# A change to a kernel

A Trainium2 kernel in raw Bass. Each change is traced through the code before it is run; then its result is given, and at the end why.

## The inputs

From the reference program:

~~~python
D_MODEL = 2048
BATCH = 1
SEQ = 512
DEPTH = 1
DEC_BATCH = 8
DEC_SEQ = 1
PAST_LEN = 4096
PAGE_SIZE = 128
ATT_HD = 64
ATT_HEADS_PER_GROUP = 8
DIL_PAIRS = ((128, 1), (512, 4), (2048, 16))
N_DIL = len(DIL_PAIRS)
ATT_WIDTH = N_DIL * ATT_HEADS_PER_GROUP * ATT_HD
QBLK = 128
CHUNK = 128
GM_HEADS = 4
GM_HD = 128
GM_WIDTH = GM_HEADS * GM_HD
MIX_WIDTH = ATT_WIDTH + GM_WIDTH
IN_WIDTH = 3 * ATT_WIDTH + 2 * GM_WIDTH
N_KEYS = 128
N_EXPERTS = N_KEYS * N_KEYS
PEER_HEADS = 8
PEER_DKEY = 256
PEER_TOPK = 16
PEER_TOK_BLOCK = 128
EPS = 1e-6
kernel_name = "hybrid_dilattn_gmlp_peer_decoder_step"
_drawn_inputs = setup_inputs
def setup_inputs(seed: int = 0) -> dict:
    key = jax.random.key(seed)
    ks = jax.random.split(key, 22)
    D = D_MODEL
    def nrm(k, shape, s):
        return jax.random.normal(k, shape, jnp.float32) * s
    nbuf = [min(w, PAST_LEN) for w, _ in DIL_PAIRS]
    return {
        "x_prompt": nrm(ks[0], (BATCH, SEQ, D), 1.0),
        "x_sample": nrm(ks[1], (DEC_BATCH, DEC_SEQ, D), 1.0),
        "c_prompt": nrm(ks[2], (BATCH, D), 1.0),
        "c_sample": nrm(ks[3], (DEC_BATCH, D), 1.0),
        "cache_kv_dil1": nrm(ks[4], (DEPTH, DEC_BATCH, nbuf[0], 2, ATT_HEADS_PER_GROUP, ATT_HD), 1.0),
        "cache_kv_dil4": nrm(ks[5], (DEPTH, DEC_BATCH, nbuf[1], 2, ATT_HEADS_PER_GROUP, ATT_HD), 1.0),
        "cache_kv_dil16": nrm(ks[6], (DEPTH, DEC_BATCH, nbuf[2], 2, ATT_HEADS_PER_GROUP, ATT_HD), 1.0),
        "w_ada": nrm(ks[7], (DEPTH, D, 6 * D), 0.5 * D ** -0.5),
        "b_ada": nrm(ks[8], (DEPTH, 6 * D), 0.02),
        "norm_g": 1.0 + nrm(ks[9], (DEPTH, 4, D), 0.05),
        "w_in": nrm(ks[10], (DEPTH, D, IN_WIDTH), D ** -0.5),
        "gm_ln_g": 1.0 + nrm(ks[11], (DEPTH, GM_HEADS, GM_HD), 0.05),
        "gm_ln_b": nrm(ks[12], (DEPTH, GM_HEADS, GM_HD), 0.02),
        "w_s": nrm(ks[13], (DEPTH, GM_HEADS, CHUNK, CHUNK), CHUNK ** -0.5),
        "b_s": 1.0 + nrm(ks[14], (DEPTH, GM_HEADS, CHUNK), 0.1),
        "w_out": nrm(ks[15], (DEPTH, MIX_WIDTH, D), MIX_WIDTH ** -0.5),
        "w_q": nrm(ks[16], (DEPTH, D, PEER_HEADS * PEER_DKEY), D ** -0.5),
        "sub_keys": nrm(ks[17], (DEPTH, 2, N_KEYS, PEER_DKEY // 2), (PEER_DKEY // 2) ** -0.5),
        "expert_u": nrm(ks[18], (DEPTH, N_EXPERTS, D), D ** -0.5),
        "expert_v": nrm(ks[19], (DEPTH, N_EXPERTS, D), 1.0),
    }
def setup_inputs(seed=0):
    import zlib
    import numpy as np
    out = dict(_drawn_inputs(seed))
    spreads = {}
    factors = {'gm_ln_b': 2.871}
    for name, (base, spread) in spreads.items():
        noise = np.random.default_rng([zlib.crc32(name.encode()), seed]).standard_normal(out[name].shape)
        drawn = base * np.exp(spread * noise) if base else spread * noise
        out[name] = __import__('jax').numpy.asarray(drawn.astype(out[name].dtype))
    for name, factor in factors.items():
        out[name] = (out[name] * factor).astype(out[name].dtype)
    return out
~~~

## The kernel

This version passes the check below. Parts that the changes do not touch are left out, as marked.

~~~python
from contextlib import ExitStack
import numpy as np
import concourse.bass as bass
from concourse import mybir
ALU = mybir.AluOpType
ACT = mybir.ActivationFunctionType
F32 = mybir.dt.float32
U32 = mybir.dt.uint32
AX_X = mybir.AxisListType.X
ds = bass.ds
P = 128
D = 2048
KD = D // P
# ... lines 14 to 16 left out
TOK = SEQ + NS
# ... lines 18 to 24 left out
WIN = 3 * ATT + 2 * GM
# ... lines 26 to 29 left out
CK = 256
R = 4
# ... lines 32 to 56 left out
class Chain:
    def __init__(self, eng, sem, base=0):
        self.eng, self.sem, self.base, self.n = eng, sem, base, 0
    def link(self, ins):
        ins.then_inc(self.sem, 1)
        self.n += 1
        self.eng.wait_ge(self.sem, self.base + self.n)
def repeat(eng, count, body):
    body(0)
    if count > 1:
        with eng.Fori(1, count) as i:
            body(i)
# ... lines 69 to 75 left out
def identity(nc, pool, ident, made):
    nc.gpsimd.memset(ident[:], 0.0).then_inc(made, 1)
    pool.wait_ge(made, 1)
    nc.gpsimd.affine_select(out=ident[:], in_=ident[:], compare_op=ALU.not_equal, fill=1.0, base=0,
                            pattern=[[-1, P]], channel_multiplier=1).then_inc(made, 1)
def modulation_stage(nc, ident, ident_made, c_prompt, c_sample, w_ada, b_ada, norm_g, mods_d):
    N = 512
    CHUNKS = 6 * D // N
    w_view = w_ada[0].rearrange("(k p) n -> p k n", p=P)
    b_row = b_ada[0:1, :]
    with Stage(nc, "ada") as m:
        cond = m.sb("cond", [ROWS, D])
        act_c = m.sb("act_c", [ROWS, D])
# ... lines 89 to 91 left out
        gains = m.sb("gains", [ROWS, 4, D])
        mods = m.sb("mods", [ROWS, 6, D])
# ... lines 94 to 102 left out
        folded, stored = m.sem("folded"), m.sem("stored")
        block = m.block()
        @block.sync
        def _(sp):
# ... lines 107 to 114 left out
            repeat(sp, CHUNKS // 2, chunk_pair)
            sp.wait_ge(folded, 4)
            sp.dma_start(mods_d.rearrange("r s n -> r (s n)"), mods_flat).then_inc(stored, 16)
            sp.wait_ge(stored, 16)
# ... lines 119 to 128 left out
        def _(pe):
# ... lines 130 to 143 left out
            repeat(pe, CHUNKS // 2, chunk_pair)
        @block.vector
        def _(dve):
            dve.wait_ge(turned, 1)
            nc.vector.tensor_copy(condT[:], psT[:]).then_inc(condT_ready, 1)
            def chunk_pair(i):
                for j in range(2):
                    dve.wait_ge(chunk_done[j], i + 1)
                    dve.wait_ge(bias_in[j], 16 * i + 16)
                    nc.vector.tensor_tensor(mods_flat[:, ds((2 * i + j) * N, N)], acc[j][0:ROWS, :], bias[:, j],
                                            ALU.add).then_inc(biased[j], 1)
            repeat(dve, CHUNKS // 2, chunk_pair)
            dve.wait_ge(g_in, 16)
            for j in range(2):
                dve.wait_ge(biased[j], CHUNKS // 2)
            for scale, g in ((SC1, 0), (SC2, 2)):
                nc.vector.scalar_tensor_tensor(mods[:, scale], mods[:, scale], 1.0, gains[:, g], ALU.add,
# ... lines 161 to 169 left out
def turn(nc, pe, src, n, psT, ident, psT_free, turned, done):
    for q in range(4):
        if done + q >= 3:
            pe.wait_ge(psT_free, done + q - 2)
        for b in range(4):
            k = 4 * q + b
            last = nc.tensor.transpose(psT[:, (done + q) % 3, b, 0:n], src[0:n, k * P:(k + 1) * P], ident[0:n, 0:n])
        last.then_inc(turned, 1)
def width(tiles):
    return sum(n for _, n, _ in tiles)
def rows_of(tiles, prompt, sample):
    return [prompt[at:at + n, :] if at < SEQ else sample for at, n, _ in tiles]
class TurnedProduct:
    def __init__(self, m, nc, ident, tiles, hT, w):
        self.nc, self.ident, self.tiles, self.hT, self.w, self.W = nc, ident, tiles, hT, w, width(tiles)
# ... lines 185 to 200 left out
    def turn_back(self, pe, c, b):
        pe.wait_ge(self.copied[b], c + 1)
        after(pe, self.used[b], c)
        for t, (_, n, col) in enumerate(self.tiles):
# ... lines 205 to 211 left out
    def place(self, dve, c, place_of):
        for b in range(2):
            dve.wait_ge(self.turned[b], c + 1)
            for t, (_, n, _) in enumerate(self.tiles):
# ... lines 216 to 220 left out
def projection_stage(nc, name, tiles, ident, x_prompt, x_sample, mods_d, w_in, proj_d, slots=None, scores_d=None):
    CHUNKS = WIN // CK
    NTL = len(tiles)
    w_view = w_in[0].rearrange("(k p) n -> p k n", p=P)
    x_rows = rows_of(tiles, x_prompt[0], x_sample.rearrange("b s d -> (b s) d"))
    proj_rows = rows_of(tiles, proj_d, proj_d[SEQ:TOK, :])
    with Stage(nc, name) as m:
        x = m.sb("x", [P, 2, D])
        sq = m.sb("sq", [P, D])
        kinds = [P, NS] if tiles[-1][1] == NS else [P]
        scale = [m.sb(f"scale{n}", [n, D]) for n in kinds]
        shift = [m.sb(f"shift{n}", [n, D]) for n in kinds]
        stat = m.sb("stat", [P, 3, NTL])
        eps = m.sb("eps", [P, 1])
        hT = m.sb("hT", [P, KD, width(tiles)])
        w = m.sb("w", [P, 2, KD, CK])
        out = m.sb("out", [P, 2, NTL, CK])
        psT = m.ps("psT", [P, 3, 4, P])
        product = TurnedProduct(m, nc, ident, tiles, hT, w) if len(kinds) == 2 else None
        acc = [] if product else [m.ps(f"acc{t}", [P, 512]) for t in range(NTL)]
        mod_in, eps_set, squared, rooted, inverse, scaled, shifted, turned, psT_free = (m.sem(s) for s in (
            "mod_in", "eps_set", "squared", "rooted", "inverse", "scaled", "shifted", "turned", "psT_free"))
        x_in, w_ready, acc_full, out_full, stored = (m.pair(s) for s in ("x_in", "w_ready", "acc_full", "out_full", "stored"))
# ... lines 244 to 249 left out
        def _(sp):
            for t, (at, n, _) in enumerate(tiles):
                if t >= 2:
                    sp.wait_ge(turned, 4 * (t - 1))
                sp.dma_start(x[0:n, t % 2], x_rows[t]).then_inc(x_in[t % 2], 16)
# ... lines 255 to 257 left out
            def load(j, c):
                sp.dma_start(w[:, j], w_view[:, :, ds(c * CK, CK)]).then_inc(w_ready[j], 16)
            def store(j, i):
                if product:
                    product.wait_for(sp, product.used, 2 * i + j + 1)
                else:
                    sp.wait_ge(out_full[j], NTL * i + NTL)
                for t, (at, n, _) in enumerate(tiles):
                    sp.dma_start(proj_rows[t][:, ds((2 * i + j) * CK, CK)], out[0:n, j, t]).then_inc(stored[j], 16)
            load(0, 0)
            load(1, 1)
            if slots:
                sp.dma_start(scores[:].rearrange("p s k -> p (s k)"), scores_d[0:P, :]).then_inc(scores_in, 16)
                sp.dma_start(slots.h2[:], slots.h2_d[0:P, :]).then_inc(slots.h2_in, 16)
            with sp.Fori(0, CHUNKS // 2 - 1) as i:
                for j in range(2):
                    if product:
                        product.wait_for(sp, product.full, 2 * i + j + 1)
                    else:
                        sp.wait_ge(acc_full[j], NTL * i + NTL)
                    load(j, 2 * i + j + 2)
                    store(j, i)
            for j in range(2):
                store(j, CHUNKS // 2 - 1)
            for j in range(2):
                sp.wait_ge(stored[j], 16 * NTL * CHUNKS // 2)
        @block.gpsimd
        def _(pool):
# ... lines 286 to 289 left out
            with pool.Fori(0, PH) as i:
                pool.wait_ge(picker.done, i + 1)
                slots.gather_round(pool, 0, i)
            with pool.Fori(PH, CHUNKS // 2 + 1) as i:
                slots.gather_round(pool, 0, i)
        @block.scalar
        def _(act):
            act.wait_ge(eps_set, 1)
            for t, (at, n, c) in enumerate(tiles):
                act.wait_ge(x_in[t % 2], 16 * (t // 2 + 1))
# ... lines 300 to 304 left out
                nc.scalar.activation(stat[0:n, 1, t:t + 1], stat[0:n, 0, t:t + 1], ACT.Sqrt, bias=eps[0:n, :],
                                     scale=1.0 / D).then_inc(rooted, 1)
# ... lines 307 to 310 left out
            def chunk_pair(i):
                for j in range(2):
# ... lines 313 to 315 left out
                    if slots:
                        for k in range(R // 2):
                            slots.weigh(act, i, R // 2 * j + k)
                    after(act, stored[j], 16 * NTL * i)
                    for t, (at, n, _) in enumerate(tiles):
                        act.wait_ge(acc_full[j], NTL * i + t + 1)
                        nc.scalar.copy(out[0:n, j, t], acc[t][0:n, 0:CK]).then_inc(out_full[j], 1)
            def picking_pair(i):
                picker.exponentials(act, i + 1)
                act.wait_ge(picker.done, i + 1)
                chunk_pair(i)
            if slots:
                picker.exponentials(act, 0)
                repeat(act, PH - 1, picking_pair)
                act.wait_ge(picker.done, PH)
                with act.Fori(PH - 1, CHUNKS // 2) as i:
                    chunk_pair(i)
            else:
                repeat(act, CHUNKS // 2, chunk_pair)
        @block.vector
        def _(dve):
            for t, (at, n, _) in enumerate(tiles):
# ... lines 338 to 347 left out
                nc.vector.tensor_tensor(xt, xt, shift[s][0:n, :], ALU.add).then_inc(shifted, 1)
            def chunk_pair(i):
                for j in range(2):
                    after(dve, stored[j], 16 * NTL * i)
                    product.place(dve, 2 * i + j, lambda t, b: out[0:tiles[t][1], j, t, b * P:(b + 1) * P])
            if product:
                repeat(dve, CHUNKS // 2, chunk_pair)
# ... lines 355 to 368 left out
            with dve.Fori(0, PH - 1) as i:
                pick(i + 1)
                slots.sum_round(dve, i)
            with dve.Fori(PH - 1, CHUNKS // 2) as i:
                slots.sum_round(dve, i)
        @block.tensor
        def _(pe):
            for t, (at, n, _) in enumerate(tiles):
                pe.wait_ge(shifted, t + 1)
                turn(nc, pe, x[:, t % 2], n, psT, ident, psT_free, turned, 4 * t)
            pe.wait_ge(psT_free, 4 * NTL)
            def chunk_pair(i):
                for j in range(2):
# ... lines 382 to 385 left out
                    after(pe, out_full[1 - j], NTL * (i + j))
                    for t, (at, n, c) in enumerate(tiles):
                        for k in range(KD):
                            last = nc.tensor.matmul(acc[t][0:n, 0:CK], hT[:, k, c:c + n], w[:, j, k, :],
                                                    start=(k == 0), stop=(k == KD - 1))
                        last.then_inc(acc_full[j], 1)
            repeat(pe, CHUNKS // 2, chunk_pair)
            if product:
                product.turn_back(pe, CHUNKS - 1, 1)
class Slots:
    def __init__(self, ctx, nc, ident, expert_u, expert_v, experts, gates, h2_d):
        self.nc, self.ident, self.experts, self.gates, self.h2_d = nc, ident, experts, gates, h2_d
# ... lines 398 to 400 left out
        self.u, self.v = buffer("u", [P, R, D]), buffer("v", [P, R, D])
        self.h2, self.sum = buffer("h2", [P, D]), buffer("sum", [P, D])
# ... lines 403 to 409 left out
        at = bass.IndirectOffsetOnAxis(ap=ids, axis=0)
        pool.indirect_dma_start(self.u[:, j], None, self.U, at).then_inc(self.u_in[j], 16)
        pool.indirect_dma_start(self.v[:, j], None, self.V, at).then_inc(self.v_in[j], 16)
    def gather_round(self, pool, t, i):
        n = ROUNDS * t + i
        for j in range(R):
            pool.wait_ge(self.dotted[j], n + 1)
            pool.wait_ge(self.v_used[j], n + 1)
            self.nc.gpsimd.tensor_copy(self.row_ids[:, j], self.experts[:, t, ds(R * i + j, 1)])\
                .then_inc(self.ids_set, 1)
            pool.wait_ge(self.ids_set, R * n + j + 1)
            pool.sem_inc(self.carrier, 1)
            self.gather(pool, j, self.row_ids[:, j])
    def dot(self, dve, n, j, h2):
        dve.wait_ge(self.u_in[j], 16 * n + 16)
        u = self.u[:, j]
        self.nc.vector.tensor_tensor_reduce(u, u, h2, 1.0, 0.0, ALU.mult, ALU.add, self.dots[:, j:j + 1])\
            .then_inc(self.dotted[j], 1)
# ... lines 428 to 432 left out
    def weigh(self, act, n, j):
        self.activate(act, n, j)
        self.nc.scalar.activation(self.weight[:, j:j + 1], self.gelu[:, j:j + 1], ACT.Copy,
                                  scale=self.gates[:, 0, ds(R * n + j, 1)]).then_inc(self.weighted[j], 1)
    def add(self, dve, n, j):
        dve.wait_ge(self.weighted[j], n + 1)
        dve.wait_ge(self.v_in[j], 16 * n + 16)
        dve.wait_ge(self.v_used[j - 1], n + 2 if j else n + 1)
        self.nc.vector.scalar_tensor_tensor(self.sum[:], self.v[:, j], self.weight[:, j:j + 1], self.sum[:],
                                            ALU.mult, ALU.add).then_inc(self.v_used[j], 1)
    def sum_round(self, dve, n):
        self.dot(dve, n, 0, self.h2[:])
        for j in range(R):
            if j + 1 < R:
                self.dot(dve, n, j + 1, self.h2[:])
            self.add(dve, n, j)
def mixer_stage(nc, name, tiles, F, ident, proj_d, cache, gm_ln_g, gm_ln_b, w_s, b_s, mix_d, outs, slots=None, base=0):
# ... lines 450 to 463 left out
    NTL = len(tiles)
    PROMPTS = NTL - samples
    round_of = lambda r, h: HEADS // R * r + (base + h // R)
    lag = lambda h: (2, 2, 5)[h] if h < 3 else 3
    with Stage(nc, name) as m:
# ... lines 469 to 518 left out
        def _(sp):
# ... lines 520 to 532 left out
            for t, (at, n, _) in enumerate(tiles[2:], 2):
# ... lines 534 to 540 left out
            repeat(sp, F, load_qk)
            def load_sample(i):
                for j in range(2):
                    b = 2 * i + j
                    row = proj_d[ds(b + SEQ, 1), :]
                    cached = [cache[g][0, ds(b, 1)].rearrange("a (j s) c h d -> (a j) s c (h d)", s=dil)[:, 0]
                              for g, (win, dil) in enumerate(WINDOWS)]
# ... lines 548 to 558 left out
            if samples:
                repeat(sp, NS // 2, load_sample)
            n = 0
            for g, (win, dil) in enumerate(WINDOWS):
# ... lines 563 to 573 left out
            sp.wait_ge(S["g_stored"], 16 * NTL)
# ... lines 575 to 577 left out
        def _(pool):
            pool.wait_ge(S["g_const"], 16 * (4 + 2 * GM_HEADS))
            nc.gpsimd.affine_select(out=wn[:], in_=wn[:], compare_op=ALU.is_ge, fill=0.0, base=0,
# ... lines 581 to 586 left out
            chain.link(nc.gpsimd.affine_select(out=near[:], in_=near[:], compare_op=ALU.is_ge, fill=NEG, base=0,
                                               pattern=[[1, F], [-1, F], [-F, P]], channel_multiplier=F))
            chain.link(nc.gpsimd.affine_select(out=near[:], in_=near[:], compare_op=ALU.is_ge, fill=NEG, base=REACH,
                                               pattern=[[-1, F], [1, F], [F, P]], channel_multiplier=-F))
            chain.link(nc.gpsimd.affine_select(out=far[:], in_=far[:], compare_op=ALU.is_ge, fill=NEG, base=0,
                                               pattern=[[0, F], [0, 2], [-1, P]], channel_multiplier=1))
            chain.link(nc.gpsimd.iota(steps[:, 2], pattern=[[-1, P]], base=P, channel_multiplier=1))
            def store_att(r):
                if slots:
                    for k in range(HEADS // R):
                        slots.gather_round(pool, 0, HEADS // R * r + (base + 1 + k))
# ... lines 598 to 600 left out
            repeat(pool, F, store_att)
# ... lines 602 to 607 left out
        def _(dve):
# ... lines 609 to 618 left out
            for t, (at, n, _) in enumerate(tiles):
# ... lines 620 to 626 left out
                g.link(nc.vector.tensor_reduce(mean, wh, AX_X, ALU.add))
# ... lines 628 to 630 left out
                nc.vector.tensor_reduce(var, sqh, AX_X, ALU.add).then_inc(S["g_var"], 1)
# ... lines 632 to 635 left out
                nc.vector.tensor_tensor(w, w, shift[0:n], ALU.add).then_inc(S["g_normed"], 1)
# ... lines 637 to 639 left out
                if n == P:
                    dve.wait_ge(S["z_done"], t + 1)
                    for h in range(GM_HEADS):
                        last = nc.vector.scalar_tensor_tensor(go[:, h], psO[:, 0, h * P:(h + 1) * P], bT[:, h:h + 1],
                                                              u[:, h], ALU.add, ALU.mult)
                else:
                    dve.wait_ge(S["g_normed"], t + 1)
                    g.link(nc.vector.tensor_tensor(go, wh, w00[:].to_broadcast(bc), ALU.mult))
                    g.link(nc.vector.tensor_tensor(go, go, b00[:].to_broadcast(bc), ALU.add))
# ... lines 649 to 659 left out
            def fold_tile(r):
                for h in range(HEADS):
# ... lines 662 to 664 left out
                    nc.vector.scalar_tensor_tensor(scores[:, h % 3, 0:NEAR], psS[:, h % 2, 0:NEAR], SCALE,
                                                   near[:, ds(r, 1)].rearrange("p a b k -> p (a b k)"), ALU.mult, ALU.add)
                    nc.vector.scalar_tensor_tensor(scores[:, h % 3, NEAR:KEYS], psS[:, 2 + h % 2, 0:KEYS - NEAR], SCALE,
                                                   far[:, ds(r, 1)].rearrange("p a b k -> p (a b k)"),
                                                   ALU.mult, ALU.add).then_inc(S["masked"], 1)
# ... lines 670 to 672 left out
                    if slots:
                        slots.dot(dve, round_of(r, h), h % R, slots.h2[:])
                        if h:
                            slots.add(dve, round_of(r, h - 1), (h - 1) % R)
                    if h >= 2:
                        finish(r, h - 2)
                if slots:
                    slots.add(dve, round_of(r, HEADS - 1), R - 1)
                finish(r, HEADS - 2)
                finish(r, HEADS - 1)
            repeat(dve, F, fold_tile)
            def sample_pair(i):
                c = Chain(dve, S["schain"], 2 * LINKS * i)
                grouped = lambda a: a.rearrange("p (g w) -> p g w", g=GROUPS)
                for j in range(2):
# ... lines 688 to 690 left out
                    nc.vector.tensor_reduce(s24[:, j], prod[:, j].rearrange("p (g h d) -> p g h d", g=GROUPS, h=HEADS),
                                            AX_X, ALU.add).then_inc(S["s_scored"], 1)
                    c.link(nc.vector.tensor_tensor(oprod[:, j], own[:, j, 0], own[:, j, 1], ALU.mult))
                    c.link(nc.vector.tensor_reduce(oself[:, j, :, 0], oprod[:, j], AX_X, ALU.add))
# ... lines 695 to 732 left out
            if samples:
                repeat(dve, NS // 2, sample_pair)
        @block.scalar
        def _(act):
            for t, (at, n, _) in enumerate(tiles):
# ... lines 738 to 762 left out
            def fold_tile(r):
# ... lines 764 to 773 left out
                for h in range(HEADS):
# ... lines 775 to 777 left out
                    if slots:
                        slots.weigh(act, round_of(r, h), h % R)
# ... lines 780 to 783 left out
            repeat(act, F, fold_tile)
# ... lines 785 to 797 left out
            if samples:
                repeat(act, NS // 2, sample_pair)
        @block.tensor
        def _(pe):
# ... lines 802 to 875 left out
            repeat(pe, F, fold_tile)
# ... lines 877 to 905 left out
            repeat(pe, NS // 2, sample_pair)
def output_stage(nc, name, tiles, ident, x_prompt, x_sample, mods_d, w_out, mix_d, hT, x1_d, h2_d, slots=None, base=0):
    CHUNKS = D // CK
    NTL = len(tiles)
    HALF = KD // 2
    w_view = w_out[0].rearrange("(k p) n -> p k n", p=P)
    x_rows = rows_of(tiles, x_prompt[0], x_sample.rearrange("b s d -> (b s) d"))
    with Stage(nc, name) as m:
        xin = m.sb("xin", [P, 2, D])
        y = m.sb("y", [P, NTL, D])
        w = m.sb("w", [P, 2, KD, CK])
# ... lines 917 to 919 left out
        if tiles[-1][1] == NS:
            for s in vec:
                vec[s].append(m.sb(f"vec_s{s}", [NS, D])[:])
        stat = m.sb("stat", [P, 6, NTL])
        eps = m.sb("eps", [P, 1])
        psT = m.ps("psT", [P, 3, 4, P])
        product = TurnedProduct(m, nc, ident, tiles, hT, w) if tiles[-1][1] == NS else None
        acc = [] if product else [m.ps(f"acc{t}", [P, 512]) for t in range(NTL)]
        mix_in, x_in, w_ready, acc_full, copied = (m.pair(s) for s in ("mix_in", "x_in", "w_ready", "acc_full", "copied"))
        mod_in, eps_set, turned, psT_free, squared, rooted, chain_v, x1_done, h2_done, stored = (m.sem(s) for s in (
            "mod_in", "eps_set", "turned", "psT_free", "squared", "rooted", "chain", "x1_done", "h2_done", "stored"))
        block = m.block()
        @block.sync
        def _(sp):
            for t, (at, n, _) in enumerate(tiles):
                if t >= 2:
                    sp.wait_ge(turned, 4 * (t - 1))
                sp.dma_start(xin[0:n, t % 2], mix_d[at:at + n, :]).then_inc(mix_in[t % 2], 16)
            def chunk_pair(i):
                for j in range(2):
                    if not product:
                        after(sp, acc_full[j], NTL * i)
                    elif not isinstance(i, int):
                        product.wait_for(sp, product.full, 2 * i + j - 1)
                    sp.dma_start(w[:, j], w_view[:, :, ds((2 * i + j) * CK, CK)]).then_inc(w_ready[j], 16)
            repeat(sp, CHUNKS // 2, chunk_pair)
            for t in range(2):
                n = tiles[t][1]
                if t == 0:
                    sp.wait_ge(turned, 4 * NTL)
                sp.dma_start(xin[0:n, t], x_rows[t]).then_inc(x_in[t], 16)
            if product:
                product.wait_for(sp, product.full, CHUNKS)
            for j in range(0 if product else 2):
                sp.wait_ge(acc_full[j], NTL * CHUNKS // 2)
            for s in (GT1, SC2, SH2):
                load_mods(sp, mods_d, s, vec[s], mod_in)
            for t, (at, n, _) in enumerate(tiles[2:], 2):
                sp.wait_ge(stored, 32 * (t - 1))
                sp.dma_start(xin[0:n, t % 2], x_rows[t]).then_inc(x_in[t % 2], 16)
        @block.gpsimd
# ... lines 961 to 967 stand in the diff
                    pool.wait_ge(stored, 32 * t)
                pool.dma_start(x1_d[at:at + n, :], xin[0:n, t % 2]).then_inc(stored, 16)
                pool.dma_start(h2_d[at:at + n, :], y[0:n, t]).then_inc(stored, 16)
            pool.wait_ge(stored, 32 * NTL)
        @block.scalar
        def _(act):
            for t, (at, n, c) in enumerate(tiles):
                for q in range(4):
                    act.wait_ge(turned, 4 * t + q + 1)
                    nc.scalar.copy(hT[:, 4 * q:4 * q + 4, c:c + n], psT[:, (4 * t + q) % 3, :, 0:n])\
                        .then_inc(psT_free, 1)
            def chunk_pair(i):
                for j in range(2):
                    if product:
                        product.copy(act, 2 * i + j)
                        continue
                    for t, (at, n, _) in enumerate(tiles):
                        if slots and t < R // 2:
                            slots.weigh(act, base + i, R // 2 * j + t)
                        act.wait_ge(acc_full[j], NTL * i + t + 1)
                        nc.scalar.copy(y[0:n, t, ds((2 * i + j) * CK, CK)], acc[t][0:n, 0:CK]).then_inc(copied[j], 1)
            repeat(act, CHUNKS // 2, chunk_pair)
            act.wait_ge(eps_set, 1)
            if product:
                product.wait_for(act, product.used, CHUNKS)
                product.wait_for(act, product.full, CHUNKS)
            for j in range(0 if product else 2):
                act.wait_ge(copied[j], NTL * CHUNKS // 2)
                act.wait_ge(acc_full[j], NTL * CHUNKS // 2)
            for t, (at, n, c) in enumerate(tiles):
                for part, src in ((0, y[0:n, t]), (1, xin[0:n, t % 2])):
                    if part:
                        act.wait_ge(x1_done, t + 1)
                    if t or part:
                        act.wait_ge(squared, 2 * t + part)
                    s = 3 * part
                    nc.scalar.activation(sq[0:n, :], src, ACT.Square, accum_out=stat[0:n, s, t:t + 1]).then_inc(squared, 1)
                    act.wait_ge(squared, 2 * t + part + 1)
                    nc.scalar.activation(stat[0:n, s + 1, t:t + 1], stat[0:n, s, t:t + 1], ACT.Sqrt, bias=eps[0:n, :],
                                         scale=1.0 / D).then_inc(rooted, 1)
                for q in range(4):
# ... lines 1009 to 1014 stand in the diff
                for j in range(2):
                    product.place(dve, 2 * i + j,
                                  lambda t, b: y[0:tiles[t][1], t, ds((2 * i + j) * CK + b * P, P)])
            if product:
                repeat(dve, CHUNKS // 2, chunk_pair)
            if slots:
                repeat(dve, CHUNKS // 2, lambda i: slots.sum_round(dve, base + i))
            chain = Chain(dve, chain_v)
            dve.wait_ge(mod_in, 16 * sum(len(v) for v in vec.values()))
            for t, (at, n, _) in enumerate(tiles):
                gate, scale, shift = (vec[s][-1 if n == NS else 0][0:n] for s in (GT1, SC2, SH2))
                yt, xt = y[0:n, t], xin[0:n, t % 2]
                dve.wait_ge(rooted, 2 * t + 1)
                chain.link(nc.vector.reciprocal(stat[0:n, 2, t:t + 1], stat[0:n, 1, t:t + 1]))
                chain.link(nc.vector.scalar_tensor_tensor(yt, yt, stat[0:n, 2, t:t + 1], gate, ALU.mult, ALU.mult))
                dve.wait_ge(x_in[t % 2], 16 * (t // 2 + 1))
                nc.vector.tensor_tensor(xt, xt, yt, ALU.add).then_inc(x1_done, 1)
                dve.wait_ge(rooted, 2 * t + 2)
# ... lines 1033 to 1038 stand in the diff
                pe.wait_ge(mix_in[t % 2], 16 * (t // 2 + 1))
                turn(nc, pe, xin[:, t % 2], n, psT, ident, psT_free, turned, 4 * t)
            pe.wait_ge(psT_free, 4 * NTL)
            def chunk_pair(i):
                for j in range(2):
                    pe.wait_ge(w_ready[j], 16 * i + 16)
                    if product:
                        product.multiply(pe, 2 * i + j, j)
                        continue
                    for t, (at, n, c) in enumerate(tiles):
                        after(pe, copied[1 - j], 0 if isinstance(i, int) and not j else NTL * (i + j - 1) + t + 1)
                        for k in range(KD):
                            last = nc.tensor.matmul(acc[t][0:n, 0:CK], hT[:, k, c:c + n], w[:, j, k, :],
                                                    start=(k == 0), stop=(k == KD - 1))
                        last.then_inc(acc_full[j], 1)
            repeat(pe, CHUNKS // 2, chunk_pair)
            if product:
                product.turn_back(pe, CHUNKS - 1, 1)
            for t, (at, n, _) in enumerate(tiles):
                pe.wait_ge(h2_done, t + 1)
                turn(nc, pe, y[:, t], n, psT, ident, psT_free, turned, 4 * (NTL + t))
class Picker:
    LINKS, MIN = 18, -3.0e38
    def __init__(self, m, nc, scores, experts, gates):
        self.nc, self.scores, self.experts, self.gates = nc, scores, experts, gates
        self.keys, self.left = m.sb("keys", [P, 2, NKEYS]), m.sb("left", [P, 2, NKEYS])
        self.best, self.place = m.sb("best", [P, 2, TOPK]), m.sb("place", [P, 2, TOPK], U32)
        self.placef = m.sb("placef", [P, 2, TOPK])
        self.sums, self.sums_left = m.sb("sums", [P, 1, TOPK * TOPK]), m.sb("sums_left", [P, 1, TOPK * TOPK])
        self.picked, self.pos = m.sb("picked", [P, 1, TOPK]), m.sb("pos", [P, 1, TOPK], U32)
        self.half, self.halff = m.sb("half", [P, 2, TOPK], U32), m.sb("halff", [P, 2, TOPK])
        self.onehot, self.found = m.sb("onehot", [P, 2 * TOPK, TOPK]), m.sb("found", [P, 2, TOPK])
        self.row, self.rows = m.sb("row", [P, TOPK]), m.sb("rows", [P, SLOTS])
        self.expo, self.total = m.sb("expo", [P, TOPK]), m.sb("total", [P, 2])
        self.iota_i, self.iota_f = m.sb("iota_i", [P, TOPK], mybir.dt.int32), m.sb("iota_f", [P, TOPK])
        self.iota_set, self.chain, self.shifted, self.exped, self.done, self.carrier = (m.sem(s) for s in (
            "iota_set", "pick_chain", "pick_shifted", "pick_exped", "pick_done", "pick_carrier"))
    def number(self, pool):
        self.nc.gpsimd.iota(self.iota_i[:], pattern=[[1, TOPK]], base=0, channel_multiplier=0).then_inc(self.iota_set, 1)
# ... lines 1078 to 1095 left out
    def pick(self, dve, h, t, n):
# ... lines 1097 to 1101 left out
        c.link(v.tensor_tensor(self.sums[:, 0].rearrange("p (a b) -> p a b", a=TOPK),
                               self.best[:, 0].unsqueeze(2).to_broadcast(shape),
                               self.best[:, 1].unsqueeze(1).to_broadcast(shape), ALU.add))
# ... lines 1105 to 1117 left out
        c.link(v.tensor_reduce(self.found[:].rearrange("p a k -> p (a k)"), self.onehot[:], AX_X, ALU.add))
        c.link(v.scalar_tensor_tensor(self.row[:], self.found[:, 0], float(NKEYS), self.found[:, 1], ALU.mult, ALU.add))
# ... lines 1120 to 1125 left out
    def gate(self, dve, h, t, n):
# ... lines 1127 to 1129 left out
        self.nc.vector.tensor_scalar(of_tile(self.gates, t, ds(TOPK * h, TOPK)), self.expo[:], self.total[:, 1:2], None,
                                     ALU.mult).then_inc(self.done, 1)
        dve.wait_ge(self.done, n + 1)
def routing_stage(nc, name, tiles, ident, w_q, sub_keys, hT, scores_d, slots=None, base=0):
    CHUNKS = D // CK
    NTL, W = len(tiles), width(tiles)
    SEG = 2 * PH
    w_view = w_q[0].rearrange("(k p) n -> p k n", p=P)
    with Stage(nc, name) as m:
        w = m.sb("w", [P, 2, KD, CK])
        qrT = m.sb("qrT", [P, SEG, W])
        keys_n, keysT = m.sb("keys_n", [P, 2, P]), m.sb("keysT", [P, 2, P])
        sc = m.sb("sc", [P, 2, SEG, NKEYS])
        acc = [m.ps(f"acc{j}", [P, 512]) for j in range(2)]
        psC = m.ps("psC", [P, SEG, NKEYS])
        keys_in, keys_turned, keys_set, scored, sc_copied = (m.sem(s) for s in (
            "keys_in", "keys_turned", "keys_set", "scored", "sc_copied"))
        w_ready, acc_full, copied, stored = (m.pair(s) for s in ("w_ready", "acc_full", "copied", "stored"))
        block = m.block()
        @block.sync
        def _(sp):
            sp.dma_start(keys_n[:], sub_keys[0].rearrange("a k c -> k a c")).then_inc(keys_in, 16)
            def chunk_pair(i):
                for j in range(2):
                    if not isinstance(i, int):
                        sp.wait_ge(acc_full[0], 2 * i + j - 1)
                        sp.wait_ge(acc_full[1], 2 * i + j - 1)
                    sp.dma_start(w[:, j], w_view[:, :, ds((2 * i + j) * CK, CK)]).then_inc(w_ready[j], 16)
            repeat(sp, CHUNKS // 2, chunk_pair)
            for t, (at, n, _) in enumerate(tiles):
                sp.wait_ge(sc_copied, t + 1)
                sp.dma_start(scores_d[at:at + n, :], sc[0:n, t % 2].rearrange("p s k -> p (s k)")).then_inc(stored[t % 2], 16)
            for j in range(2):
                sp.wait_ge(stored[j], 16 * ((NTL + 1 - j) // 2))
# ... lines 1164 to 1170 stand in the diff
            nc.scalar.copy(keysT[:], psC[:, 0:2]).then_inc(keys_set, 1)
            def chunk_pair(i):
                for j in range(2):
                    for b in range(2):
                        if slots:
                            slots.weigh(act, base + i, R // 2 * j + b)
                        act.wait_ge(acc_full[b], 2 * i + j + 1)
                        nc.scalar.copy(flat(qrT[:, ds(2 * (2 * i + j) + b, 1)]), acc[b][:, 0:W]).then_inc(copied[b], 1)
            repeat(act, CHUNKS // 2, chunk_pair)
            for t, (at, n, _) in enumerate(tiles):
                act.wait_ge(scored, t + 1)
# ... lines 1182 to 1191 stand in the diff
            for a in range(2):
                last = nc.tensor.transpose(psC[:, a], keys_n[:, a], ident[:])
            last.then_inc(keys_turned, 1)
            def chunk_pair(i):
                for j in range(2):
                    pe.wait_ge(w_ready[j], 16 * i + 16)
                    for b in range(2):
                        after(pe, copied[b], 2 * i + j)
                        for k in range(KD):
                            last = nc.tensor.matmul(acc[b][:, 0:W], w[:, j, k, b * P:(b + 1) * P], hT[:, k, :],
                                                    start=(k == 0), stop=(k == KD - 1))
                        last.then_inc(acc_full[b], 1)
            repeat(pe, CHUNKS // 2, chunk_pair)
            pe.wait_ge(keys_set, 1)
            for b in range(2):
                pe.wait_ge(copied[b], CHUNKS)
            for t, (at, n, c) in enumerate(tiles):
                if t:
                    pe.wait_ge(sc_copied, t)
                for s in range(SEG):
                    last = nc.tensor.matmul(psC[0:n, s], qrT[:, s, c:c + n], keysT[:, s % 2], start=True, stop=True)
                last.then_inc(scored, 1)
def expert_stage(nc, ident, mods_d, x1_d, h2_d, scores_d, slots, base, experts, gates, outs):
    N = 512
    SEG = 2 * PH
    LAST = NT * ROUNDS
    with Stage(nc, "exp") as m:
        x1, y = m.sb("x1", [P, D]), m.sb("y", [P, D])
        gain_p, gain_s = m.sb("gain_p", [P, D]), m.sb("gain_s", [NS, D])
        h2_odd, h2_s = m.sb("h2_odd", [P, D]), m.sb("h2_s", [P, 2, D])
        scores = m.sb("scores", [P, SEG, NKEYS])
        diag = m.sb("diag", [P, R, P])
# ... lines 1224 to 1228 left out
        acc = m.ps("acc", [P, D])
# ... lines 1230 to 1234 left out
        chain_v, tile_dotted, acc_full, squared, rooted, y_done, stored, s_turned, s_kept = (m.sem(s) for s in (
            "chain_v", "tile_dotted", "acc_full", "squared", "rooted", "y_done", "stored", "s_turned", "s_kept"))
        block = m.block()
        h2 = lambda t: h2_odd if t % 2 else slots.h2
# ... lines 1239 to 1241 left out
        def over_rounds(eng, t, own, middle, plain):
            at = base
# ... lines 1244 to 1254 left out
        def _(sp):
            load_mods(sp, mods_d, GT2, [gain_p, gain_s], gain_in)
            for t in range(NT):
                if t:
                    sp.wait_ge(tile_dotted, t)
                if t + 1 < NT:
                    sp.dma_start(h2(t + 1)[:], h2_d[rows(t + 1), :]).then_inc(slots.h2_in, 16)
                    if t:
                        sp.wait_ge(picker.done, n_pick(t + 1, 0))
                    sp.dma_start(scores_flat, scores_d[rows(t + 1), :]).then_inc(scores_in, 16)
                else:
                    sp.wait_ge(picker.done, n_pick(NT, 0))
                    sp.dma_start(scores_flat[0:NS], scores_d[SEQ:TOK, :]).then_inc(scores_in, 16)
                if t:
                    sp.wait_ge(y_done, t)
                    sp.dma_start(outs[0][0, rows(t - 1), :], y[:]).then_inc(stored, 16)
                sp.dma_start(x1[:], x1_d[rows(t), :]).then_inc(x1_in, 16)
            for b in range(NS):
                if b >= 2:
                    sp.wait_ge(slots.dotted[(b - 2) % R], LAST + (b - 2) // R + 2)
                sp.dma_start(h2_s[:, b % 2], bcast(h2_d[SEQ + b:SEQ + b + 1, :], P)).then_inc(h2_s_in[b % 2], 16)
                if b == 1:
                    sp.wait_ge(y_done, NT)
                    sp.dma_start(outs[0][0, rows(NT - 1), :], y[:]).then_inc(stored, 16)
                    sp.dma_start(x1[0:NS], x1_d[SEQ:TOK, :]).then_inc(x1_in, 16)
            sp.wait_ge(y_done, NT + 1)
            sp.dma_start(outs[1].rearrange("b s d -> (b s) d"), y[0:NS]).then_inc(stored, 16)
            sp.wait_ge(stored, 16 * (NT + 1))
        @block.gpsimd
        def _(pool):
# ... lines 1285 to 1288 left out
            for t in range(NT):
                if t == 0:
                    with pool.Fori(base + 1, ROUNDS) as i:
                        slots.gather_round(pool, 0, i)
                    continue
                with pool.Fori(0, PH) as i:
                    pool.wait_ge(picker.done, i + n_pick(t, 1))
                    slots.gather_round(pool, t, i)
                with pool.Fori(PH, ROUNDS) as i:
                    slots.gather_round(pool, t, i)
# ... lines 1299 to 1305 left out
        def _(dve):
            picker.prepare(dve)
            def finish_tile(n, gain, t):
# ... lines 1309 to 1313 left out
                nc.vector.tensor_tensor(y[0:n], y[0:n], x1[0:n], ALU.add).then_inc(y_done, 1)
# ... lines 1315 to 1317 left out
            def tile(t):
                dve.wait_ge(slots.h2_in, 16 * t + 16)
                def plain(i):
                    for j in range(R):
                        slots.dot(dve, i + ROUNDS * t, j, h2(t)[:])
# ... lines 1323 to 1346 left out
            for b in range(NS):
                dve.wait_ge(h2_s_in[b % 2], 16 * (b // 2 + 1))
                slots.dot(dve, LAST + b // R, b % R, h2_s[:, b % 2])
            finish_tile(NS, gain_s, NT)
        @block.scalar
        def _(act):
            def weigh(t, i, j):
                n = ROUNDS * t + i
                slots.activate(act, n, j)
                nc.scalar.activation(slots.weight[:, j:j + 1], slots.gelu[:, j:j + 1], ACT.Copy,
                                     scale=gates[:, t, ds(R * i + j, 1)]).then_inc(weight_set, 1)
                act.wait_ge(weight_set, R * (n - base) + j + 1)
                nc.scalar.activation(diag[:, j], ident[:], ACT.Copy, scale=slots.weight[:, j:j + 1])\
                    .then_inc(slots.weighted[j], 1)
            def norm(n, t):
                act.wait_ge(acc_full, t + 1)
                if t:
                    act.wait_ge(stored, 16 * t)
# ... lines 1365 to 1367 left out
                nc.scalar.activation(stat[0:n, 1:2], stat[0:n, 0:1], ACT.Sqrt, bias=eps[0:n], scale=1.0 / D)\
                    .then_inc(rooted, 1)
            def tile(t):
                def plain(i):
                    for j in range(R):
                        weigh(t, i, j)
                def own(h, i):
                    picker.exponentials(act, h + n_pick(t, 0))
                    act.wait_ge(picker.done, h + n_pick(t, 0))
                    plain(i)
                def middle(at):
                    if t + 1 < NT:
                        picker.exponentials(act, n_pick(t + 1, 0))
                        act.wait_ge(picker.done, n_pick(t + 1, 1))
                        return 0
                    with act.Fori(0, PH) as h:
                        picker.exponentials(act, h + n_pick(NT, 0))
                        act.wait_ge(picker.done, h + n_pick(NT, 0))
# ... lines 1386 to 1400 left out
        def _(pe):
            pe.wait_ge(const, 3)
            def spread(lhsT, rows, **flags):
                for c in range(D // N):
                    last = nc.tensor.matmul(acc[:, c * N:(c + 1) * N], lhsT, rows[:, c * N:(c + 1) * N], **flags)
                return last
            def add(n):
                for j in range(R):
                    pe.wait_ge(slots.weighted[j], n + 1)
                    pe.wait_ge(slots.v_in[j], 16 * n + 16)
                    spread(diag[:, j], slots.v[:, j], start=False, stop=False).then_inc(slots.v_used[j], 1)
            def tile(t):
                if t == 0:
                    spread(ident[:], slots.sum, start=True, stop=False)
                else:
                    pe.wait_ge(rooted, t)
                    for c in range(D // N):
                        nc.tensor.matmul(acc[:, c * N:(c + 1) * N], zero[:, 0:P], zero[:], start=True, stop=False)
                with pe.Fori(base if t == 0 else 0, ROUNDS) as i:
                    add(ROUNDS * t + i)
                for c in range(D // N):
# ... lines 1422 to 1425 left out
            pe.wait_ge(picker.done, PH * NT)
# ... lines 1427 to 1429 left out
            for b in range(NS):
# ... lines 1431 to 1433 left out
                for c in range(D // N):
                    last = nc.tensor.matmul(acc[0:NS, c * N:(c + 1) * N], col[:, b], slots.v[:, j, c * N:(c + 1) * N],
                                            start=(b == 0), stop=(b == NS - 1))
                last.then_inc(slots.v_used[j], 1)
            for j in range(R):
                pe.wait_ge(slots.v_used[j], LAST + NS // R + 1)
            pe.sem_inc(acc_full, 1)
def program(nc, x_prompt, x_sample, c_prompt, c_sample, cache1, cache4, cache16, w_ada, b_ada, norm_g, w_in,
            gm_ln_g, gm_ln_b, w_s, b_s, w_out, w_q, sub_keys, expert_u, expert_v, outs):
    scratch = lambda name, shape: nc.dram_tensor(name, shape, F32, kind="Internal").ap()
    mods_d = scratch("mods_d", (ROWS, 6, D))
    proj_d = scratch("proj_d", (TOK, WIN))
    mix_d = scratch("mix_d", (TOK, D))
    x1_d = scratch("x1_d", (TOK, D))
    h2_d = scratch("h2_d", (TOK, D))
    scores_d = scratch("scores_d", (TOK, 2 * PH * NKEYS))
    with ExitStack() as ctx:
        ident = ctx.enter_context(nc.sbuf_tensor("ident", [P, P], F32))
        ident_made = nc.alloc_semaphore("ident_made")
        modulation_stage(nc, ident, ident_made, c_prompt, c_sample, w_ada, b_ada, norm_g, mods_d)
        buffer = lambda name, shape, dt=F32: ctx.enter_context(nc.sbuf_tensor(name, shape, dt))
        cache = (cache1, cache4, cache16)
        experts, gates = buffer("experts", [P, NT + 1, SLOTS], U32), buffer("gates", [P, NT + 1, SLOTS])
        projection_stage(nc, "proj1", FIRST, ident, x_prompt, x_sample, mods_d, w_in, proj_d)
        mixer_stage(nc, "mix1", FIRST, 1, ident, proj_d, cache, gm_ln_g, gm_ln_b, w_s, b_s, mix_d, outs)
        with nc.sbuf_tensor("hT1", [P, KD, width(FIRST)], F32) as hT:
            output_stage(nc, "out1", FIRST, ident, x_prompt, x_sample, mods_d, w_out, mix_d, hT, x1_d, h2_d)
            routing_stage(nc, "route1", FIRST, ident, w_q, sub_keys, hT, scores_d)
        slots = Slots(ctx, nc, ident, expert_u, expert_v, experts, gates, h2_d)
        projection_stage(nc, "proj2", SECOND, ident, x_prompt, x_sample, mods_d, w_in, proj_d, slots, scores_d)
        done = WIN // CK // 2
        mixer_stage(nc, "mix2", SECOND, NT, ident, proj_d, cache, gm_ln_g, gm_ln_b, w_s, b_s, mix_d, outs, slots, done)
# ... lines 1466 to 1474 stand in the diff
_OUTS = [(1, SEQ, D), (NS, 1, D)] + [(1, 1, min(w, SEQ), 2, HEADS, HD) for w, _ in WINDOWS] \
    + [(1, NS, 1, 2, HEADS, HD)] * 3 + [(1, NS, 1, GM_HEADS, GM // GM_HEADS)]
def kernel(**inputs):
    import concourse.bacc as _bacc
    from concourse.bass_utils import run_bass_kernel_spmd as _run
    nc = _bacc.Bacc("TRN2", target_bir_lowering=False, num_devices=1)
    arrays, args = {}, []
    for name in _INS:
        a = np.ascontiguousarray(inputs[name])
        arrays[f"in_{name}_dram"] = a
        args.append(nc.dram_tensor(f"in_{name}_dram", a.shape, mybir.dt.from_np(a.dtype), kind="ExternalInput").ap())
    outs = [nc.dram_tensor(f"out_{i}_dram", shape, F32, kind="ExternalOutput").ap() for i, shape in enumerate(_OUTS)]
    program(nc, *args, outs)
    r = _run(nc, [arrays], core_ids=[0])
    return tuple(r.results[0][f"out_{i}_dram"] for i in range(len(_OUTS)))
~~~

## The check

Each version is built for the chip and then run in the instruction-level simulator with its race detector on. The run must end, and the outputs must be finite and agree with the reference within bounds. A version can fail by a data race, a semaphore race, a deadlock, NaN or inf, wrong values, a read of memory that it has not written, or a refusal by the build. The simulator fills memory that was never written with NaN and refuses most reads of bytes that still belong to an earlier tile.

## Change 1, to the kernel above

~~~diff
--- before.py
+++ after.py
@@ -961,7 +961,7 @@
         def _(pool):
             nc.gpsimd.memset(eps[:], EPS).then_inc(eps_set, 1)
             if slots:
-                repeat(pool, CHUNKS // 2, lambda i: slots.gather_round(pool, 0, base + 1 + i))
+                repeat(pool, CHUNKS // 2 + 1, lambda i: slots.gather_round(pool, 0, base + 1 + i))
             for t, (at, n, _) in enumerate(tiles):
                 pool.wait_ge(h2_done, t + 1)
                 if t:
@@ -1009,6 +1009,10 @@
                     act.wait_ge(turned, 4 * (NTL + t) + q + 1)
                     nc.scalar.copy(hT[:, 4 * q:4 * q + 4, c:c + n], psT[:, (4 * (NTL + t) + q) % 3, :, 0:n])\
                         .then_inc(psT_free, 1)
+                if slots:
+                    slots.weigh(act, base + CHUNKS // 2, t)
+            if slots:
+                slots.weigh(act, base + CHUNKS // 2, R - 1)
         @block.vector
         def _(dve):
             def chunk_pair(i):
@@ -1033,6 +1037,14 @@
                 chain.link(nc.vector.reciprocal(stat[0:n, 5, t:t + 1], stat[0:n, 4, t:t + 1]))
                 chain.link(nc.vector.scalar_tensor_tensor(yt, xt, stat[0:n, 5, t:t + 1], scale, ALU.mult, ALU.mult))
                 nc.vector.tensor_tensor(yt, yt, shift, ALU.add).then_inc(h2_done, 1)
+                if slots:
+                    slots.dot(dve, base + CHUNKS // 2, t, slots.h2[:])
+                    if t:
+                        slots.add(dve, base + CHUNKS // 2, t - 1)
+            if slots:
+                slots.dot(dve, base + CHUNKS // 2, R - 1, slots.h2[:])
+                for j in range(R - 2, R):
+                    slots.add(dve, base + CHUNKS // 2, j)
         @block.tensor
         def _(pe):
             for t, (at, n, _) in enumerate(tiles):
@@ -1164,7 +1176,7 @@
         @block.gpsimd
         def _(pool):
             if slots:
-                repeat(pool, CHUNKS // 2, lambda i: slots.gather_round(pool, 0, base + 1 + i))
+                repeat(pool, CHUNKS // 2 + 1, lambda i: slots.gather_round(pool, 0, base + 1 + i))
         @block.scalar
         def _(act):
             act.wait_ge(keys_turned, 1)
@@ -1182,10 +1194,14 @@
                 if t >= 2:
                     act.wait_ge(stored[t % 2], 16 * (t // 2))
                 nc.scalar.copy(sc[0:n, t % 2], psC[0:n]).then_inc(sc_copied, 1)
+                if slots:
+                    slots.weigh(act, base + CHUNKS // 2, t)
+            if slots:
+                slots.weigh(act, base + CHUNKS // 2, R - 1)
         @block.vector
         def _(dve):
             if slots:
-                repeat(dve, CHUNKS // 2, lambda i: slots.sum_round(dve, base + i))
+                repeat(dve, CHUNKS // 2 + 1, lambda i: slots.sum_round(dve, base + i))
         @block.tensor
         def _(pe):
             pe.wait_ge(keys_in, 16)
@@ -1466,9 +1482,9 @@
         done += NT * HEADS // R
         with nc.sbuf_tensor("hT2", [P, KD, width(SECOND)], F32) as hT:
             output_stage(nc, "out2", SECOND, ident, x_prompt, x_sample, mods_d, w_out, mix_d, hT, x1_d, h2_d, slots, done)
-            done += D // CK // 2
+            done += D // CK // 2 + 1
             routing_stage(nc, "route2", SECOND, ident, w_q, sub_keys, hT, scores_d, slots, done)
-            done += D // CK // 2
+            done += D // CK // 2 + 1
         expert_stage(nc, ident, mods_d, x1_d, h2_d, scores_d, slots, done, experts, gates, outs)
 _INS = ['x_prompt', 'x_sample', 'c_prompt', 'c_sample', 'cache_kv_dil1', 'cache_kv_dil4', 'cache_kv_dil16', 'w_ada',
         'b_ada', 'norm_g', 'w_in', 'gm_ln_g', 'gm_ln_b', 'w_s', 'b_s', 'w_out', 'w_q', 'sub_keys', 'expert_u', 'expert_v']
~~~

### Trace

1. The diff, hunk by hunk.
 - Output stage, GpSimd: the `gather_round` loop goes from `CHUNKS // 2` to `CHUNKS // 2 + 1` trips. It touches `u`, `v`, `row_ids`, `dotted`, `v_used`, `ids_set`, `u_in`, `v_in`.
 - Output stage, ScalarE: `weigh(act, base + CHUNKS // 2, t)` at the end of each tile, and one for `R - 1` after the loop. It touches `weight`, `gelu`, `gates`, `weighted`.
 - Output stage, VectorE: a `dot` per tile, an `add` from the second tile on, then one more `dot` and two `add`s. It touches `dotted`, `v_used`, `slots.sum`.
 - Routing stage, GpSimd: one more gather trip.
 - Routing stage, ScalarE: a `weigh` per tile and one after the loop.
 - Routing stage, VectorE: one more `sum_round`.
 - `program`: `done` grows by `D // CK // 2 + 1` after each stage.

2. Constants. `CHUNKS = D // CK` is 2048 / 256 = 8, so `CHUNKS // 2` is 4. `WIN` is 3·1536 + 2·512 = 5632, so projection does 22 / 2 = 11 rounds. The mixer adds 4·8 / 4 = 8, taking NT as 512 / 128 = 4, so the output stage has `base` = 19. It now works rounds 19 to 23, routing has `base` = 24 and works 24 to 28, and the expert stage starts at 29. With 8·16 = 128 slots and R = 4, ROUNDS is 32, so the expert stage still has rounds 29, 30 and 31, with `pool.Fori(base + 1, ROUNDS)` gathering 30 and 31. The hand-over holds by index: the output stage gathers 20 to 24, and 24 is the first round that routing sums.

3. The starting value of the counters. The set-up lines are left out, but printed waits fix it. `add` has `dve.wait_ge(self.v_used[j - 1], n + 2 if j else n + 1)`: for n = 0, j = 1 it asks `v_used[0]` to be 2 after a single add, so the counter starts at 1 or more. The expert stage ends on `pe.wait_ge(slots.v_used[j], LAST + NS // R + 1)`, which is all rounds plus 1. For `dotted`, `sp.wait_ge(slots.dotted[(b - 2) % R], LAST + (b - 2) // R + 2)` at b = 2 asks for LAST + 2 once LAST + 1 dots are done on that slot. Both counters therefore start at 1, and after round n each reads n + 2.

4. What the extra gather needs. `gather_round(pool, 0, n)` does, for each j, `pool.wait_ge(self.dotted[j], n + 1)` and `pool.wait_ge(self.v_used[j], n + 1)`. By step 3 these are met when round n − 1 has been dotted and added for that j. Trips: first, i = 0, gathers round 20 and needs round 19; a middle trip, i = 2, gathers 22 and needs 21; i = 3 gathers 23 and needs 22. Rounds 19 to 22 are summed by `repeat(dve, CHUNKS // 2, lambda i: slots.sum_round(dve, base + i))`, which stands before the VectorE tile loop. The new trip, i = 4, gathers 24 and needs `dotted[j]` and `v_used[j]` at 25, so round 23 must be dotted and added.

5. Where round 23 is worked. VectorE does `slots.dot(dve, base + CHUNKS // 2, t, ...)` at the end of tile t and `add` of `t - 1` when t is at least 1. By hand: tile 0 dots j = 0; tile 1 dots j = 1 and adds j = 0; tile 2 dots j = 2 and adds j = 1; after the loop, with three tiles, j = 3 is dotted and j = 2 and 3 are added. The definition of SECOND is left out; the tail `range(R - 2, R)` covers each j exactly once only for NTL = 3.

6. What GpSimd does after the gathers. The same queue then runs the stores: `pool.wait_ge(h2_done, t + 1)`, `pool.dma_start(x1_d[...]...).then_inc(stored, 16)` and the matching `h2_d` store. Question: does anything round 23 needs depend on those stores? The waits sit in one instruction stream, so no store can be issued before all four j of round 24 have passed theirs.

7. Following `stored`. The sync queue has, for `tiles[2:]`, `sp.wait_ge(stored, 32 * (t - 1))` and then the load of `xin[0:n, t % 2]` with `x_in[t % 2]`. For t = 2 it waits for `stored` at 32, that is, both stores of tile 0. On VectorE, tile 2 has `dve.wait_ge(x_in[t % 2], 16 * (t // 2 + 1))`, which is `x_in[0]` at 32. The first 16 come from the tile 0 load; the second 16 only from the load behind `stored`.

8. Running it. Tile 0 and tile 1 need only `x_in[0]` and `x_in[1]` at 16, loaded early. VectorE finishes tile 0, dots slot 0; ScalarE weighs slot 0 after its tile 0 copies; VectorE finishes tile 1, dots slot 1 and adds slot 0. GpSimd in round 24 passes j = 0 (`dotted[0]` = 25, `v_used[0]` = 25). At j = 1 `dotted[1]` is 25, but `v_used[1]` is still 24: the add of slot 1 comes at the end of tile 2. VectorE in tile 2 waits on `x_in[0]` at 32; sync waits on `stored` at 32; GpSimd has issued no store, so `stored` is 0. The cycle is GpSimd → VectorE tile 2 → sync → GpSimd.

9. Is there another source for any link? `stored` in this stage is incremented only by the two GpSimd DMAs shown. `v_used[1]` for round 23 comes only from the VectorE `add`, PE in this stage never touching it. If NTL were 2, no `weigh` or `dot` would ever name slot 2 of round 23, and `add` of j = 2 would wait on `weighted[2]` for ever. If NTL were 4, tile 2 closes the same cycle. The outcome does not depend on the left-out line.

10. Would something fail earlier? The new `weigh` reads `gates` columns up to 4·23 + 3 = 95, inside 128. `weigh` writes `weight[:, j]` on ScalarE, and VectorE's `add` waits on `weighted[j]`; the reuse of `gelu` inside `activate` lies in left-out lines, but the call order and its counts match earlier rounds. `dot` writes `u[:, j]` after `u_in[j]`, and round 23 was gathered at i = 3. No new tensor or PSUM bank appears. The routing hunk has no later stores on its GpSimd queue, and its last gather follows a `sum_round` that waits on `weigh` after each tile's copy; no cycle appears there.

11. Weighing. The new accesses before tile 2 are ordered by counters that agree. The cycle of step 8 rests on printed waits, holds on every schedule, and stops the second output stage before any result is stored from it. The forecast is a deadlock in the output stage, with GpSimd waiting on `v_used[1]`, VectorE on `x_in[0]` and sync on `stored`.

Verdict before the run: it deadlocks (chance of passing: 3 in 100).

### Result

The version deadlocked.

~~~text
DeadlockException: Deadlock detected!
simulate(): machine quiescent with 11 timeline(s) still parked — deadlock:
  Core 0: DVE waits for SP, SP waits for PL, PL waits for PE, PE waits for DVE.
  The program has branches, so an instruction said to be still to come may never run.
  Core 0: DVE is stuck at I-5778 (TensorTensor, kernel.py:1035): out2_x_in0 (Sem127) is 16 and must be >= 32. SP I-5291 (DMACopy, kernel.py:959) would add 16, but SP is stuck at it.
  Core 0: SP is stuck at I-5291 (DMACopy, kernel.py:959): out2_stored (Sem144) is 0 and must be >= 32. PL I-5421 (DMACopy, kernel.py:969) would add 16, but comes 28 instructions after I-10058, where PL is stuck; 5 more instructions would add to it.
  Core 0: PL is stuck at I-10058 (FusedRegOps, just before kernel.py:418): slots_v_used1 (Sem118) is 24 and must be >= 25. PE I-9646 (Matmult, kernel.py:1421) would add 1, but comes 232 instructions after I-6141, where PE is stuck; 8 more instructions would add to it.
  Core 0: PE is stuck at I-6141 (EventSema
~~~

## Trying a fix

Step 8 found this: `out2_x_in0` at 16 of 32, `out2_stored` at 0 of 32 and `slots_v_used1` at 24 of 25 close its cycle. The cut message names PE's later increment, not VectorE's. The stores must precede round 24's gather.

~~~diff
--- before.py
+++ after.py
@@ -962,5 +962,5 @@
             nc.gpsimd.memset(eps[:], EPS).then_inc(eps_set, 1)
             if slots:
-                repeat(pool, CHUNKS // 2 + 1, lambda i: slots.gather_round(pool, 0, base + 1 + i))
+                repeat(pool, CHUNKS // 2, lambda i: slots.gather_round(pool, 0, base + 1 + i))
             for t, (at, n, _) in enumerate(tiles):
                 pool.wait_ge(h2_done, t + 1)
@@ -969,4 +969,6 @@
                 pool.dma_start(x1_d[at:at + n, :], xin[0:n, t % 2]).then_inc(stored, 16)
                 pool.dma_start(h2_d[at:at + n, :], y[0:n, t]).then_inc(stored, 16)
+            if slots:
+                slots.gather_round(pool, 0, base + 1 + CHUNKS // 2)
             pool.wait_ge(stored, 32 * NTL)
         @block.scalar
~~~

The stores then wait only on `h2_done` and `stored`, so sync can load tile 2 and VectorE can finish round 23. The last gather still follows those adds, and round 24 is gathered before routing sums it. Counts and buffers stay the same. The remaining risk is a fault that the deadlock hid, in `activate` or in the left-out round split of the expert stage, which now starts at 29. A pass is likely. Chance of passing: 84 in 100.

The patched version passed the check.

The pass bears out the order on the GpSimd queue and the start of the expert stage at round 29; the patched version was not run on a chip. The patch cures the fault and keeps every added round. "The stores must precede" is too wide: sync waits only for tile 0's pair, so the gather could stand after that pair. It gives up gathering slot 0 of round 24 before tile 2's stores.

## Why change 1 failed

The rule is that a queue issues in order, so a parked gather holds back every store behind it; the order of the printed GpSimd code decides the case. Before the change the last gather was round 23, needing only round 22, which `sum_round` finishes before the tile loop. A chip would hang too (not run): the Trainium skill, Debugging Trainium Hangs, lists unsatisfiable semaphore waits as a cause.

The trace in hindsight. The forecast was right, and step 8 decided it. Step 3 inferred from printed waits, the set-up lines being left out, that the counters start at 1; the count printed for `slots_v_used1` after round 22 bears that out for slot 1. Step 5 left the tile count open; the message's one store plus 5 more on `out2_stored`, at two stores per tile, gives three tiles. Step 10's bound of column 95 holds only for the `weigh` added in the output stage; the one added in routing works round 28 and reads up to 4·28 + 3 = 115, which is also inside 128. Step 10 leaned on left-out lines of `activate`; the first run stopped too early to test them fully, and the patched version, which runs the added rounds to the end, passed.

To carry over. When a wait for later work is added to a queue that also issues stores behind it, follow each store's semaphore to see whether that later work itself waits for the stores.
